# A change to a kernel

A Trainium2 kernel in raw Bass. Each change is traced through the code before it is run; then its result is given, and at the end why.

## The inputs

From the reference program:

~~~python
D_MODEL = 1024
BATCH = 1
SEQ = 1024
DEPTH = 2
DEC_BATCH = 8
DEC_SEQ = 1
PAST_LEN = 4096
PAGE_SIZE = 128
N_EVEN = (DEPTH + 1) // 2
N_ODD = DEPTH // 2
A_HEADS = 4
A_DK = 128
A_DV = 128
A_QK = A_HEADS * A_DK
A_WIDTH = A_HEADS * A_DV
A_CONV_CH = 2 * A_QK + A_WIDTH
CONV_W = 4
DELTA_CHUNK = 64
B_HEADS = 8
B_KV = 2
B_HPG = B_HEADS // B_KV
B_DH = 64
B_WIDTH = B_HEADS * B_DH
N_BRANCH = 3
B_KV_COLS = N_BRANCH * 2 * B_KV * B_DH
CMP_BLK = 32
SEL_BLK = 64
SEL_TOPK = 16
WINDOW = 512
SEL_QBLK = 64
WIN_QBLK = 128
B_SCALE = B_DH ** -0.5
EVEN_SIZES = (A_CONV_CH, A_HEADS, A_HEADS, A_WIDTH, B_WIDTH, B_KV_COLS, B_HEADS * N_BRANCH)
EVEN_IN = A_CONV_CH + 2 * A_HEADS + A_WIDTH + B_WIDTH + B_KV_COLS + B_HEADS * N_BRANCH
C_HEADS = 4
C_DK = 128
C_DV = 256
C_QK = C_HEADS * C_DK
C_WIDTH = C_HEADS * C_DV
C_LOWRANK = 16
GLA_TAU = 16.0
GLA_CHUNK = 16
ODD_SIZES = (C_QK, C_QK, C_WIDTH, C_LOWRANK, C_WIDTH)
ODD_IN = 2 * C_QK + 2 * C_WIDTH + C_LOWRANK
NEG = -1e30
~~~

The reference program's inputs, by name, type and shape:

~~~text
x_prompt: float32 [1, 1024, 1024]
x_sample: float32 [8, 1, 1024]
cache_nsa_kv: float32 [320, 1, 128, 4, 2, 64]
state_nsa_win: float32 [1, 8, 512, 2, 2, 64]
state_delta_conv: float32 [1, 8, 3, 1536]
state_delta_S: float32 [1, 8, 4, 128, 128]
state_gla_S: float32 [1, 8, 4, 128, 256]
page_table: int32 [8, 32]
w_in_even: float32 [1, 1024, 3360]
conv_w_delta: float32 [1, 4, 1536]
delta_A_log: float32 [1, 4]
delta_dt_bias: float32 [1, 4]
delta_norm_g: float32 [1, 128]
w_out_even: float32 [1, 1024, 1024]
w_in_odd: float32 [1, 1024, 3088]
w_gla_gate2: float32 [1, 16, 512]
b_gla_gate2: float32 [1, 512]
gla_norm_g: float32 [1, 256]
w_out_odd: float32 [1, 1024, 1024]
w_ffn_gate: float32 [2, 1024, 2816]
w_ffn_up: float32 [2, 1024, 2816]
w_ffn_down: float32 [2, 2816, 1024]
ln_g: float32 [2, 2, 1024]
ln_b: float32 [2, 2, 1024]
~~~

## The kernel

This version passes the check below. Parts that the changes do not touch are left out, as marked.

~~~python
import math
from contextlib import ExitStack, contextmanager
import numpy as np
import concourse.bass as bass
from concourse import mybir
from concourse.alu_op_type import AluOpType as ALU
ACT = mybir.ActivationFunctionType
F32 = mybir.dt.float32
I32 = mybir.dt.int32
F32R = mybir.dt.float32r
AX = mybir.AxisListType
P = 128
# ... lines 13 to 15 left out
TT = T // P
NS = 8
# ... lines 18 to 23 left out
NEG = -1e30
# ... lines 25 to 31 left out
NSMALL = 96
OR_, OQ, OK, OV, OG1 = 0, 8, 12, 16, 24
LEVELS = 7
SMALL_LEVELS = 5
def constants():
    i = np.arange(P)
    ident = np.eye(P, dtype=np.float32)
    level = np.zeros((P, LEVELS, P), np.float32)
# ... lines 40 to 43 left out
    own32 = i[:, None] // 32 * 32 + np.arange(32)[None, :]
    small = [np.take_along_axis(level[:, lv], own32, 1) for lv in range(SMALL_LEVELS)]
    level = np.concatenate(small + [level[:, lv] for lv in range(SMALL_LEVELS, LEVELS)]
                           + [np.take_along_axis(ident, own32, 1)], 1)
    upper = (i[:, None] <= i[None, :]).astype(np.float32)
    causal = np.where(i[None, :] <= i[:, None], 0, NEG).astype(np.float32)
    oldest = np.where(i[None, :] > i[:, None], 0, NEG).astype(np.float32)
    qpos = (np.arange(TT) * P)[None, :, None] + i[:, None, None]
    ok = (np.arange(32)[None, None, :] + 1) * 32 <= qpos + 1
    cmp_add = np.where(ok, 0, NEG).astype(np.float32).reshape(P, -1)
    cmp_one = ok.astype(np.float32).reshape(P, -1)
    pool = np.where(i[:, None] // 32 == np.arange(32)[None, :], 1 / 32, 0).astype(np.float32)
    rowsel = np.zeros((NSMALL, 8, P), np.float32)
    for h in range(HEADS):
        rowsel[R_BETA + h, h] = 1
        rowsel[R_G + h, 4 + h] = 1
    sh = np.arange(64)
    group = ((sh[:, None] // 8 == sh[None, :] // 8) & (sh[:, None] % 8 // 4 == sh[None, :] % 8 // 4)).astype(np.float32)
    own = (np.arange(8)[:, None] == sh[None, :] // 8).astype(np.float32)
# ... lines 63 to 68 stand in the diff
    }
class Res:
    pass
@contextmanager
def phase(nc):
    with nc.cleanup_on_exit():
        with ExitStack() as ctx:
            yield ctx
# ... lines 77 to 86 left out
class Ring:
# ... lines 88 to 98 left out
    def split_first(self, pool):
        for u in range(2):
# ... lines 101 to 103 left out
            pool.tensor_tensor(self.lo[:, u], self.raw[:, u], self.hi[:, u].bitcast(F32), ALU.subtract)
def load_phase(nc, r, ring):
    with phase(nc) as ctx:
# ... lines 107 to 146 left out
        def _(v):
# ... lines 148 to 151 left out
            for n, (_, rows) in enumerate(tiles):
                for half in range(2):
                    v.wait_ge(x_rounded, 2 * n + 1 + half)
                    v.tensor_tensor(r.Xl[:, 4 * half:4 * half + 4, n * P:n * P + rows],
                                    r.ps[:, n % 2 * 2 + half, :].rearrange("p (k t) -> p k t", k=4)[:, :, 0:rows],
                                    r.Xh[:, 4 * half:4 * half + 4, n * P:n * P + rows].bitcast(F32),
                                    ALU.subtract).then_inc(x_kept, 1)
# ... lines 159 to 178 left out
def split_weights(pool, r, w_in, w_split, raw, hi, lo, steps, per, first=0):
    if first:
        pool.sem_inc(w_split, 4)
    ones = r.ones[:].unsqueeze(1).to_broadcast([P, raw.shape[2], P])
    with pool.Fori(first, steps // 2) as i:
        for u in range(2):
# ... lines 185 to 187 left out
            pool.tensor_tensor(lo[:, u], raw[:, u], hi[:, u].bitcast(F32), ALU.subtract).then_inc(w_split, 1)
def project_even_phase(nc, r, name, chunks, load, out, small, ring):
    total = chunks[-1][1]
    flat = out[:].rearrange("p k n -> p (k n)")
    with phase(nc) as ctx:
# ... lines 193 to 222 left out
        def _(pool):
# ... lines 224 to 229 left out
            pool.tensor_tensor(lo[:, 0], raw[:, 0], hi[:, 0].bitcast(F32), ALU.subtract).then_inc(w_split, 1)
# ... lines 231 to 301 left out
class Norm:
    def __init__(self, nc, tag, ln, rows, low):
        self.ln, self.rows, self.low = ln, rows, low
        (self.totalled, self.mean_ready, self.centred, self.squared, self.halved, self.folded, self.var_ready,
         self.logged, self.rstd_ready, self.scaled, self.rounded, self.low_ready) = [
            nc.alloc_semaphore(tag + s) for s in (
                "_totalled", "_mean_ready", "_centred", "_squared", "_halved", "_folded", "_var_ready", "_logged",
                "_rstd_ready", "_scaled", "_rounded", "_low_ready")]
def chain_phase(nc, r, layer, tag, lay, load_out, reload, odd=None):
# ... lines 311 to 321 left out
    with phase(nc) as ctx:
# ... lines 323 to 353 left out
        rows_in, row_mean, row_centred, row_squared, row_logged, row_rstd, row_shaped, row_settled = [
            nc.alloc_semaphore(f"{tag}_{name}") for name in
# ... lines 356 to 368 left out
        def _(sp):
# ... lines 370 to 418 left out
            if not odd:
                for dst, src in ((g_row, r.ln_g_rows), (b_row, r.ln_b_rows)):
                    sp.dma_start(dst[:], src[2 * layer + 1:2 * layer + 2, :].to_broadcast([P, D])).then_inc(rows_in, 16)
# ... lines 422 to 427 left out
        def _(pool):
            def split(w_in, need, w_split, n, whi, wraw, wlo):
# ... lines 430 to 432 left out
                pool.tensor_tensor(wlo, wraw, whi.bitcast(F32), ALU.subtract).then_inc(w_split, 1)
# ... lines 434 to 779 left out
        def _(v):
# ... lines 781 to 797 left out
            def centre(nm, c):
                v.wait_ge(nm.mean_ready, c + 1)
                v.tensor_tensor(r.X[:, :, cols(c)], r.X[:, :, cols(c)],
                                r.ps[:, 6, 0:CW].unsqueeze(1).to_broadcast([P, KD, CW]),
                                ALU.subtract).then_inc(nm.centred, 1)
# ... lines 803 to 808 left out
            def low(nm, c):
                for k in range(KD):
                    v.wait_ge(nm.rounded, KD * c + k + 1)
                    v.scalar_tensor_tensor(out=nm.low[:, k, cols(c)], in0=nm.rows[:, k, cols(c)],
                                           scalar=r.lnb[:, nm.ln * KD + k:nm.ln * KD + k + 1],
                                           in1=r.Xh[:, k, cols(c)].bitcast(F32), op0=ALU.add,
                                           op1=ALU.subtract).then_inc(nm.low_ready, 1)
# ... lines 816 to 824 left out
            for k in range(KD):
                v.wait_ge(h_rounded, k + 1)
                v.tensor_tensor(H8lo[:, k, :], H8[:, k, :], h_hi[:, k, :].bitcast(F32), ALU.subtract).then_inc(h_split, 1)
# ... lines 828 to 869 left out
            def split_f(k):
                v.wait_ge(f_rounded, k + 1)
                v.tensor_tensor(Flo[:, k, :], F[:, k, :], f_hi[:, k % KH, :].bitcast(F32),
                                ALU.subtract).then_inc(f_split, 1)
# ... lines 874 to 987 left out
def rows_gates_phase(nc, r):
    S = r.H[:, SMALL, :]
    B, G, C, Z = slice(R_BETA, R_BETA + 4), slice(R_G, R_G + 4), slice(R_NSA, R_NSA + 24), slice(0, NSMALL)
    R = 64
    win = r.state_nsa_win[0].rearrange("b (j p) c g d -> b p j c (g d)", p=P)
    with phase(nc) as ctx:
        def sb(name, shape):
            return ctx.enter_context(nc.sbuf_tensor("rg_" + name, shape, F32))
# ... lines 996 to 999 left out
        (rows_turned, rows_kept, half_kept, stored, q_zero, q_spread, k_turned, kt_kept, win_scored, sw_kept,
         tables_set, ones_kept, par_in, beta_exped, nsa_exped, rate_ready, z_ready, abs_ready, abs_exped, abs_logged,
         one_added, gates_ready, softplus_ready, g_ready, g_summed, tok_turned, tok_kept) = [
            nc.alloc_semaphore("rg_" + s) for s in
# ... lines 1004 to 1130 left out
        def _(v):
# ... lines 1132 to 1170 left out
            v.wait_ge(ones_kept, 2)
            v.tensor_tensor_scan(S[G, 0:T], keep[G, :], z[G, 0:T], 0.0, ALU.mult, ALU.add)
            v.tensor_copy(S[G, T:N], z[G, T:N]).then_inc(g_summed, 1)
            for n in range(7, 11):
                rows(n)
            v.wait_ge(win_scored, NS)
            v.tensor_copy(r.SW[:, 0:512], r.ps[0:R, 6, :]).then_inc(sw_kept, 1)
            v.wait_ge(tok_turned, 1)
# ... lines 1179 to 1185 stand in the diff
    cache = r.cache.rearrange("n e t c g d -> (n e) t (c g d)")
    n_pool = r.cache.shape[0]
    H4 = range(HEADS)
    def sel_groups(t):
        bl = list(range(t + 1))
        return [bl[s:s + 4] for s in range(0, len(bl), 4)]
    def win_groups(t):
        bl = [None] + list(range(max(0, t - 4), t + 1))
# ... lines 1194 to 1196 left out
    for t, g in UNITS[:NU]:
        first.append(first[-1] + len(sel_groups(t)) + len(win_groups(t)))
    GT = first[-1]
    with phase(nc) as ctx:
        def sb(name, shape, dt=F32):
            return ctx.enter_context(nc.sbuf_tensor("ec_" + name, shape, dt))
# ... lines 1203 to 1221 left out
        tables = room((SMALL_LEVELS + 1) * 32 + (LEVELS - SMALL_LEVELS) * P)
        n32, nfull = SMALL_LEVELS * 32, (LEVELS - SMALL_LEVELS) * P
        level32 = tables[:, 0:n32].rearrange("p (l n) -> p l n", n=32)
        level = tables[:, n32:n32 + nfull].rearrange("p (l n) -> p l n", n=P)
        ident32 = tables[:, n32 + nfull:n32 + nfull + 32].unsqueeze(1).to_broadcast([P, 4, 32])
        A32, D32, DT32, PS32 = [room(4, 32) for _ in range(4)]
        key_tile = lambda name, at_: nc.alloc_sbuf_tensor_at("ec_" + name, [P, T], F32R, offset=r.h_base + at_ * N * 4)
        q_tiles = lambda name, offset: nc.alloc_sbuf_tensor_at("ec_" + name, [P, 2, P], F32R, offset=offset)
        KSEL = [key_tile("ksel0", SMALL), key_tile("ksel1", K_SEL)]
        KWIN = [sb("kwin0", [P, T], F32R), key_tile("kwin1", K_WIN)]
        am = room(8 * P)
        sel_high = nc.alloc_sbuf_tensor_at("ec_sel_high", [P, T], F32R, offset=r.x_base + (at[0] - 8 * P) * 4)
        QQ = [q_tiles("q0", r.x_base + at[0] * 4), q_tiles("q1", r.h_base + (V_WIN * N + 6 * P) * 4)]
        room(2 * P)
# ... lines 1236 to 1242 stand in the diff
        SQ = sb("sq", [P, 8, P])
        RN, win_high = ctx.enter_context(twin(nc, "ec_rn", [P, 8, P]))
        win_high = win_high[:].rearrange("p h n -> p (h n)")
        QT, KTd, VT, GB, BB, DL, DLB, EG, QG, QK, KE, S = [
            sb(n, [P, 4, P]) for n in ("qt", "kt", "vt", "gb", "bb", "dl", "dlb", "eg", "qg", "qk", "kd", "s")]
        AM = am.rearrange("p (u h n) -> p u h n", u=2, h=4)
        AM32 = am[:, 0:2 * P].rearrange("p (u h n) -> p u h n", u=2, h=4)
        AT, Dm, DT, PS, KBG, RO = BB, QT, KTd, DLB, VT, GB
        WT, VB, VN, OS = SQ[:, 0:4, :], SQ[:, 4:8, :], RN[:, 0:4, :], RN[:, 4:8, :]
        tk, e4, bg = sb("tk", [P, 12]), sb("e4", [P, 8]), sb("bg", [P, 4])
        (tables_in, means_ready, vcb_turned, vcb_kept, q_ready, sel_scored, win_scored, sel_masked, win_masked,
         sel_top, win_top, sel_exped, win_exped, sel_coef, win_coef, sel_scaled, win_scaled, turned, kept, o_ready,
         o_kept, cmp_weighed) = [nc.alloc_semaphore("ec_" + s) for s in
                    ("tables_in", "means_ready", "vcb_turned", "vcb_kept", "q_ready", "sel_scored", "win_scored",
                     "sel_masked", "win_masked", "sel_top", "win_top", "sel_exped", "win_exped", "sel_coef",
# ... lines 1258 to 1269 stand in the diff
                     "s_ready", "chunk_done", "stored")]
        q_zero, q_spread, k_turned, kt_kept, pooled, mean_kept, sc_ready, sc_kept, sc_stored = [
            nc.alloc_semaphore("es_" + s) for s in
            ("q_zero", "q_spread", "k_turned", "kt_kept", "pooled", "mean_kept", "sc_ready", "sc_kept", "sc_stored")]
        mean_stored = [nc.alloc_semaphore(f"es_mean_stored{u}") for u in range(2)]
        v_packed = [nc.alloc_semaphore(f"es_v_packed{u}") for u in range(2)]
        shifted = nc.alloc_semaphore("es_shifted")
        k_rounded, k_lowered, k_ready, kc_rounded, kc_ready, q_rounded = [nc.alloc_semaphore("ec_" + s) for s in (
# ... lines 1278 to 1297 left out
        def raw_q(i, pos, rows):
            t = ORDER[pos % TT]
            return flat[rows, bass.ds(i * N + (pos // TT * N + Q_B * N + t * P), P)]
        def spans(t):
            lo = max(0, t - 4) * P
            return lo, (t + 1) * P
        @block.sync
# ... lines 1305 to 1311 stand in the diff
                c, s = divmod(n, NS)
                if n >= 2:
                    sp.wait_ge(k_turned, n - 1)
                for j in range(PGRP):
                    at_ = s * PAGES + c * PGRP + j
                    page = sp.value_load(r.pages[0:1, at_:at_ + 1], min_val=0, max_val=n_pool - 1)
                    sp.dma_start(KP[s % 2][:, j, :],
# ... lines 1319 to 1325 left out
                    sp.dma_start(r.sc_means[s, c * PGRP + j], means[32 * j:32 * j + 4, s % 2, :]
                                 ).then_inc(mean_stored[s % 2], 16)
            def store_scores(pair):
                c, p = divmod(pair, NS // 2)
                sp.wait_ge(sc_kept, pair + 2)
                for q in range(2):
                    s = 2 * p + q
# ... lines 1333 to 1347 stand in the diff
            sp.dma_start(r.o_dS_p[0, 0].rearrange("h d e -> d h e"), S[:]).then_inc(stored, 16)
            sp.wait_ge(stored, 16)
            sp.wait_ge(sc_stored, 32 * (TT * NS // 2) + 16)
            sp.wait_ge(shifted, 16)
            for u in range(2):
                sp.wait_ge(mean_stored[u], 64 * (TT * NS // 2) + 64)
# ... lines 1354 to 1360 stand in the diff
                if lv < SMALL_LEVELS:
                    pool.tensor_tensor(AM32[:, lv % 2], A32, level32[:, lv, :].unsqueeze(1).to_broadcast([P, 4, 32]),
                                       ALU.mult).then_inc(am_ready, 1)
                else:
                    pool.tensor_tensor(AM[:, lv % 2], AT[:],
                                       level[:, lv - SMALL_LEVELS, :].unsqueeze(1).to_broadcast([P, 4, P]),
                                       ALU.mult).then_inc(am_ready, 1)
            pool.wait_ge(tables_in, 128)
            with pool.Fori(0, TT) as c:
                cols = bass.ds(c * P, P)
                pool.wait_ge(uw_ready, c + 1)
                pool.wait_ge(tables_in, 128)
                pool.tensor_copy(VT[:], r.H[:, V_A:V_A + 4, cols]).then_inc(v_copied, 1)
                pool.wait_ge(rn_ready, c + 1)
                pool.wait_ge(tables_in, 128)
# ... lines 1376 to 1383 stand in the diff
                pool.wait_ge(a32_ready, c + 1)
                masked(c, 0)
                pool.wait_ge(am_ready, c * LEVELS + 1)
                pool.tensor_tensor(DT32, ident32, AM32[:, 0], ALU.subtract).then_inc(dt_updated, 1)
                masked(c, 1)
                pool.memset(Dm[:], 0.0)
                pool.memset(DT[:], 0.0).then_inc(cleared, 1)
# ... lines 1391 to 1393 left out
                pool.wait_ge(at_ready, c + 1)
# ... lines 1395 to 1401 left out
        def _(pe):
# ... lines 1403 to 1405 left out
            def scores_sel(i, j):
                t, g = UNITS[j]
                lo, hi = spans(t)
                pe.wait_ge(q_ready, i * NU + (j + 1))
                pe.wait_ge(sel_exped, i * NU + (j + 1))
                for s in range(0, hi, 512):
                    e = min(hi, s + 512)
                    mm = score(s_sel[:, s:e], g, KSEL[g][:, s:e])
                mm.then_inc(sel_scored, 1)
# ... lines 1415 to 1422 stand in the diff
                score(s_win[:, 640:672], g, KCMP[g][:]).then_inc(win_scored, 1)
            def turn_sel(i, j, n):
                t, g = UNITS[j]
                if n >= len(sel_groups(t)):
                    return
                pe.wait_ge(sel_scaled, i * NU + (j + 1))
                pe.wait_ge(kept, i * GT + (first[j] + n + 1))
# ... lines 1430 to 1432 left out
            def turn_win(i, j, n):
                t, g = UNITS[j]
                if n >= len(win_groups(t)):
                    return
                lo = max(0, t - 4)
                pe.wait_ge(win_scaled, i * NU + (j + 1))
                pe.wait_ge(kept, i * GT + (first[j] + len(sel_groups(t)) + n + 1))
                for q, b in enumerate(win_groups(t)[n]):
                    src = Pcmp[:] if b is None else Pwin[:, (b - lo) * P:(b - lo + 1) * P]
                    mm = pe.transpose(r.ps[:, 4, q * P:(q + 1) * P], src, r.ident[:])
# ... lines 1443 to 1448 stand in the diff
                        half = slice(64 * h, 64 * h + 64)
                        pe.matmul(O[half, :], r.VR[:, b, half], PTs[h][:, b, :], start=(b == 0), stop=False)
            def values_win(i, j):
                t, g = UNITS[j]
                pe.wait_ge(kept, i * GT + (first[j + 1] + 1))
                win = [b for grp in win_groups(t) for b in grp]
                for n, b in enumerate(win):
# ... lines 1456 to 1463 left out
            def pages_mean(c, s):
# ... lines 1465 to 1469 left out
                for j in range(PGRP):
                    mm = pe.matmul(r.ps[32 * j:32 * j + 32, 5, 0:2 * P], pool32[:], KP[s % 2][:, j, 0:2 * P],
# ... lines 1472 to 1495 left out
            def delta(c, k):
# ... lines 1497 to 1501 left out
                elif k == 1:
                    pe.wait_ge(tk_ready, c + 1)
                    pe.wait_ge(logged, c + 1)
                    for b, at_ in ((6, 4), (7, 0)):
                        for h in H4:
                            mm = pe.matmul(bank(b)[:, h, :], tk[:, at_ + h:at_ + h + 1].to_broadcast([P, P]),
                                           r.ident[:], start=True, stop=True)
                    mm.then_inc(rows_ready, 1)
                elif k == 2:
# ... lines 1511 to 1514 left out
                    pe.wait_ge(qk_ready, c + 1)
                    for h in H4:
                        mm = pe.transpose(bank(7)[:, h, :], KTd[:, h, :], r.ident[:])
                    mm.then_inc(kv_turned, 1)
                elif k == 3:
                    pe.wait_ge(kdv_ready, c + 1)
                    pe.wait_ge(kbg_ready, c + 1)
                    each(6, KTd, KTd)
                    each(7, KTd, QT).then_inc(kk_ready, 1)
                elif k == 4:
                    pe.wait_ge(am_ready, c * LEVELS + 1)
                    pe.wait_ge(at_ready, c + 1)
# ... lines 1527 to 1554 left out
                elif k == 18:
# ... lines 1556 to 1561 left out
                    pe.wait_ge(qg_ready, c + 1)
# ... lines 1563 to 1578 left out
            pe.wait_ge(vcb_kept, 1)
            pe.wait_ge(q_spread, 1)
            pe.wait_ge(tables_in, 128)
            pe.sem_inc(turned, 1)
            pe.sem_inc(o_ready, 1)
            pe.sem_inc(uw_ready, 1)
            pe.sem_inc(ws_ready, 1)
            pe.wait_ge(k_ready, 1)
# ... lines 1587 to 1592 stand in the diff
                    for u in range(HALF):
# ... lines 1594 to 1605 stand in the diff
                            values_sel(i, j)
                            turn_win(i, j, 1)
                            delta(c, step(3 * u + 2))
                            pages_turn(c, u)
                            values_win(i, j)
                            pages_score(c, u)
                        else:
                            turn_win(i, j, 0)
# ... lines 1614 to 1617 left out
        def _(act):
            act.preload_act_table_set("natural_log_exp_and_others")
            def exp_sel(i, j):
                t, g = UNITS[j]
                s, hi = j % 2, spans(t)[1]
                if j:
                    act.wait_ge(turned, i * GT + (first[j - 1] + len(sel_groups(UNITS[j - 1][0])) + 1))
                act.wait_ge(sel_top, i * NU + (j + 1))
                act.activation(Psel[:, 0:hi], s_sel[:, 0:hi], ACT.Exp, bias=ntop[:, s, 1:2],
                               accum_out=den[:, s, 1:2]).then_inc(sel_exped, 1)
            def exp_win(i, j):
                t, g = UNITS[j]
                s, w = j % 2, spans(t)[1] - spans(t)[0]
                act.wait_ge(turned, i * GT + (first[j] + 1))
                act.wait_ge(win_top, i * NU + (j + 1))
                act.activation(Pcmp[:, 0:32], s_win[:, 640:672], ACT.Exp, bias=ntop[:, s, 0:1],
                               accum_out=den[:, s, 0:1])
                act.activation(Pwin[:, 0:w], s_win[:, 0:w], ACT.Exp, bias=ntop[:, s, 2:3],
                               accum_out=den[:, s, 2:3]).then_inc(win_exped, 1)
# ... lines 1637 to 1659 left out
            def values_scaled(c):
                act.wait_ge(decay_ready, c + 1)
                act.wait_ge(kv_turned, c + 1)
                for h in H4:
                    act.activation(VB[:, h, :], bank(6)[:, h, :], ACT.Copy, scale=tk[:, h:h + 1])
            def keys_scaled(c):
                act.wait_ge(kbg_ready, c + 1)
                for h in H4:
                    mm = act.activation(KE[:, h, :], bank(7)[:, h, :], ACT.Copy, scale=e4[:, 4 + h:5 + h])
                mm.then_inc(kdv_ready, 1)
            def delta(c, k):
# ... lines 1671 to 1676 left out
                elif k == 1:
                    act.wait_ge(decay_in, c + 1)
                    act.activation(DL[:], DL[:], ACT.Exp)
                    act.activation(EG[:], GB[:], ACT.Exp)
                    act.activation(e4[:], tk[:, 4:12], ACT.Exp).then_inc(decay_ready, 1)
# ... lines 1682 to 1715 left out
            act.sem_inc(win_exped, 1)
            act.sem_inc(kept, 1)
            act.wait_ge(tables_in, 128)
            exp_sel(0, 0)
            with act.Fori(0, TT // 2) as i:
                for half in range(2):
                    c = i * 2 + half
                    for u in range(HALF):
# ... lines 1724 to 1737 stand in the diff
                            delta(c, step(3 * u + 1))
# ... lines 1739 to 1745 stand in the diff
                        pages_kept(c, u)
                        if u == 0:
                            delta(c, 1)
        @block.vector
        def _(v):
            def lower_q(i, j):
                pos, g = j // 2 + 1, j % 2
                own_ = slice(64 * g, 64 * g + 64)
                v.wait_ge(q_rounded, i * NU + (j + 3))
                v.scalar_tensor_tensor(out=QQ[g][own_, 1, :], in0=raw_q(i, pos, own_), scalar=0.125,
                                       in1=QQ[g][own_, 0, :].bitcast(F32), op0=ALU.mult,
                                       op1=ALU.subtract).then_inc(q_ready, 1)
# ... lines 1758 to 1769 left out
            for n, (high, tile0, tile1, raw) in enumerate(((sel_high[:], KSEL[0], KSEL[1], K_SEL),
                                                           (win_high, KWIN[0], KWIN[1], K_WIN))):
                v.wait_ge(k_rounded, 2 * n + 1)
                v.tensor_tensor(tile0[64:128, :], r.H[0:64, raw, 0:T], tile0[0:64, :].bitcast(F32),
                                ALU.subtract).then_inc(k_lowered, 1)
                v.wait_ge(k_lowered, 2 * n + 1)
                v.wait_ge(k_rounded, 2 * n + 2)
                v.tensor_tensor(tile1[0:64, :], r.H[64:128, raw, 0:T], high[64:128, :].bitcast(F32),
                                ALU.subtract).then_inc(k_lowered, 1)
# ... lines 1779 to 1786 left out
            for g in range(2):
                rows = slice(64 * g, 64 * g + 64)
                mm = v.tensor_tensor(KCMP[g][64 - 64 * g:128 - 64 * g, :], kcb[rows, :], KCMP[g][rows, :].bitcast(F32),
                                     ALU.subtract)
# ... lines 1791 to 1799 left out
            v.sem_inc(o_kept, 1)
# ... lines 1801 to 1807 left out
            def fetch(i, pos):
                t = ORDER[pos % TT]
# ... lines 1810 to 1814 left out
            def max_sel(i, j):
                t, g = UNITS[j]
                s, hi = j % 2, spans(t)[1]
                v.wait_ge(sel_scored, i * NU + (j + 1))
                v.tensor_tensor(s_sel[:, hi - P:hi], s_sel[:, hi - P:hi], causal[:], ALU.add).then_inc(sel_masked, 1)
                v.wait_ge(sel_masked, i * NU + (j + 1))
                v.tensor_reduce(ntop[:, s, 1:2], s_sel[:, 0:hi], AX.X, ALU.max, negate=True).then_inc(sel_top, 1)
            def max_win(i, j):
                t, g = UNITS[j]
                lo, hi = spans(t)
                s, w = j % 2, hi - lo
                v.wait_ge(win_scored, i * NU + (j + 2))
                v.tensor_tensor(s_win[:, w - P:w], s_win[:, w - P:w], causal[:], ALU.add)
                if t >= 4:
                    v.tensor_tensor(s_win[:, 0:P], s_win[:, 0:P], oldest[:], ALU.add)
                v.tensor_tensor(s_win[:, 640:672], s_win[:, 640:672], cmp_add[:, t, :], ALU.add).then_inc(win_masked, 1)
                v.wait_ge(win_masked, i * NU + (j + 1))
                v.tensor_reduce(ntop[:, s, 0:1], s_win[:, 640:672], AX.X, ALU.max, negate=True)
                v.tensor_reduce(ntop[:, s, 2:3], s_win[:, 0:w], AX.X, ALU.max, negate=True).then_inc(win_top, 1)
            def weigh_sel(i, j):
                t, g = UNITS[j]
                s, hi, pos = j % 2, spans(t)[1], j // 2
                v.wait_ge(sel_exped, i * NU + (j + 2))
                v.reciprocal(coef[:, s, 1:2], den[:, s, 1:2]).then_inc(sel_coef, 1)
                v.wait_ge(sel_coef, i * NU + (j + 1))
                v.tensor_scalar(Psel[:, 0:hi], Psel[:, 0:hi], coef[:, s, 1:2], gates[:, pos % 2, g, 1:2], ALU.mult,
                                ALU.mult).then_inc(sel_scaled, 1)
            def weigh_win(i, j):
                t, g = UNITS[j]
                s, w, pos = j % 2, spans(t)[1] - spans(t)[0], j // 2
                v.wait_ge(win_exped, i * NU + (j + 2))
                v.reciprocal(coef[:, s, 0:3:2], den[:, s, 0:3:2]).then_inc(win_coef, 1)
                v.wait_ge(win_coef, i * NU + (j + 1))
# ... lines 1848 to 1856 left out
            def evict(i, j):
                t, g = UNITS[j]
                v.wait_ge(o_ready, i * TT + (j // 2 + 2))
                v.tensor_scalar(flat[:, bass.ds(i * N + (Q_B * N + t * P), P)], O, 1.0, None, ALU.mult).then_inc(o_kept, 1)
# ... lines 1861 to 1868 left out
            def begin(c):
                v.tensor_copy(tk[:, 0:4], r.tok[:, bass.ds(c, 1), R_BETA:R_BETA + 4].squeeze(1))
                v.tensor_copy(tk[:, 4:8], r.tok[:, bass.ds(c, 1), R_G:R_G + 4].squeeze(1)).then_inc(tk_ready, 1)
            def delta(c, k):
                if k == 1:
                    v.wait_ge(rows_ready, c + 1)
                    v.wait_ge(chunk_done, c + 1)
                    v.tensor_copy(GB[:], bank(6))
# ... lines 1877 to 1883 stand in the diff
                    v.tensor_tensor(bg[:], tk[:, 0:4], e4[:, 0:4], ALU.mult).then_inc(bg_ready, 1)
                    v.wait_ge(bg_ready, c + 1)
                    v.wait_ge(kv_turned, c + 1)
                    for h in H4:
                        mm = v.tensor_scalar(KBG[:, h, :], bank(7)[:, h, :], bg[:, h:h + 1], None, ALU.mult)
                    mm.then_inc(kbg_ready, 1)
                elif k == 3:
                    v.wait_ge(dlb_ready, c + 1)
                    v.wait_ge(kk_ready, c + 1)
# ... lines 1893 to 1896 left out
                    v.tensor_tensor(AT[:], bank(6), DLB[:], ALU.mult).then_inc(at_ready, 1)
                    v.tensor_tensor(QK[:], bank(7), DL[:], ALU.mult).then_inc(qk_kept, 1)
                elif k == 4:
                    v.wait_ge(qg_ready, c + 1)
                    v.wait_ge(p_ready, c * LEVELS + 1)
                    v.tensor_tensor(D32, ident32, bank32(6), ALU.subtract).then_inc(d_updated, 1)
                elif 6 <= k <= 16 and k % 2 == 0:
# ... lines 1904 to 1906 left out
                    if lv < LEVELS - 1:
                        v.wait_ge(d_ready, c * (LEVELS - 2) + lv)
                        if lv < SMALL_LEVELS - 1:
                            mm = v.tensor_tensor(D32, D32, bank32(d_bank(lv)), ALU.subtract)
                        elif lv == SMALL_LEVELS - 1:
                            for g in range(4):
                                at_ = slice(32 * g, 32 * g + 32)
                                mm = v.tensor_tensor(own(Dm, g), D32[at_], bank32(d_bank(lv))[at_], ALU.subtract)
                        else:
                            mm = v.tensor_tensor(Dm[:], Dm[:], bank(d_bank(lv)), ALU.subtract)
                        mm.then_inc(d_updated, 1)
                    v.wait_ge(dt_ready, c * (LEVELS - 1) + lv)
                    if lv < SMALL_LEVELS - 1:
                        mm = v.tensor_tensor(DT32, DT32, bank32(p_bank(lv)), ALU.subtract)
                    elif lv == SMALL_LEVELS - 1:
                        for g in range(4):
                            at_ = slice(32 * g, 32 * g + 32)
                            mm = v.tensor_tensor(own(DT, g), DT32[at_], bank32(p_bank(lv))[at_], ALU.subtract)
                    else:
                        mm = v.tensor_tensor(DT[:], DT[:], bank(p_bank(lv)), ALU.subtract)
# ... lines 1927 to 1934 left out
                                                    in1=bank(7)[:, h, :], op0=ALU.mult, op1=ALU.add)
                    mm.then_inc(s_ready, 1)
                elif k == 20:
                    v.wait_ge(ro_ready, c + 1)
                    v.scalar_tensor_tensor(out=RO[:], in0=bank(6), scalar=ng[:, 0:1], in1=RO[:], op0=ALU.mult,
                                           op1=ALU.mult).then_inc(o_scaled, 1)
            for pos in range(2):
# ... lines 1942 to 1947 stand in the diff
                    c = i * 2 + half
                    for u in range(HALF):
                        j = half * HALF + u
                        if u == 0:
                            begin(c)
                        if j and j % 2 == 0:
                            evict(i, j - 1)
                        if u % 2 == 0 and u:
# ... lines 1956 to 1962 stand in the diff
                        if u == 1:
# ... lines 1964 to 1970 stand in the diff
                            delta(c, step(3 * u + 2))
                        weigh_sel(i, j + 1)
                        if j % 2:
                            fetch(i, (j - 1) // 2 + 2)
                        if u == 0:
                            delta(c, 1)
                        elif u % 2 or u == 6:
# ... lines 1978 to 1980 left out
                evict(i, NU - 1)
                scores_kept(i * 2 + 1, HALF - 1)
def gla_phase(nc, r, first):
# ... lines 1984 to 1996 left out
    with phase(nc) as ctx:
        def sb(name, shape):
            return ctx.enter_context(nc.sbuf_tensor("gl_" + name, shape, F32))
# ... lines 2000 to 2002 left out
        ATT, RO, OS, S = sb("att", [P, 4, P]), sb("ro", [P, 4, P]), sb("os", [P, 8, P]), sb("s", [P, 4, GV])
        upper, keep16 = sb("upper", [P, P]), sb("keep16", [P, P])
# ... lines 2005 to 2045 left out
        def wide(small, n):
            return small.unsqueeze(3).to_broadcast([P, 4, small.shape[2], n])
# ... lines 2048 to 2052 left out
        def _(sp):
            sp.dma_start(g2, r.w_g2).then_inc(gate_in, 16)
            sp.dma_start(b2[:], r.b_g2).then_inc(gate_in, 16)
            sp.dma_start(upper[:], r.c_upper).then_inc(upper_in, 16)
# ... lines 2057 to 2059 left out
            def load_row(s):
                sp.dma_start(VB[s % 2], r.v_rows[s:s + 1, :].to_broadcast([P, 4 * GV])).then_inc(vb_in[s % 2], 16)
# ... lines 2062 to 2087 left out
        def _(pool):
# ... lines 2089 to 2130 left out
            for c in range(TT - 1):
# ... lines 2132 to 2136 left out
                if c == TT - 3:
# ... lines 2138 to 2140 left out
                    pool.tensor_tensor(first_lo[:], first_raw[:], first_hi[:].bitcast(F32), ALU.subtract)
# ... lines 2142 to 2354 left out
        def _(v):
            v.memset(S[:], 0.0).then_inc(s_ready, 1)
            v.memset(V[:], 0.0).then_inc(v_zero, 1)
            def log_gates(c):
# ... lines 2359 to 2364 left out
                for u in range(2):
                    v.wait_ge(logged, 2 * c + u + 1)
                    la = r.LA[:, 2 * u:2 * u + 2, gate_cols(c)]
                    mm = v.tensor_tensor(la, la, az[u], ALU.subtract)
# ... lines 2369 to 2403 left out
            def mask(n):
# ... lines 2405 to 2407 left out
                v.tensor_tensor(ATT[:], bank(3), upper[:].unsqueeze(1).to_broadcast([P, 4, P]), ALU.mult).then_inc(att_kept, 1)
# ... lines 2409 to 2473 left out
def sample_even_phase(nc, r, first):
    R = 64
# ... lines 2476 to 2480 left out
    S = x[:, 0:NS * 512].rearrange("p (s h e) -> p s h e", s=NS, h=4)
# ... lines 2482 to 2493 left out
    with phase(nc) as ctx:
        def sb(name, shape):
            return ctx.enter_context(nc.sbuf_tensor("se_" + name, shape, F32))
        VP = [sb(f"vp{u}", [P, PAGES + PGRP, P]) for u in range(2)]
        VP += [FLAT[:, u * SLOT:(u + 1) * SLOT].rearrange("p (n e) -> p n e", e=P) for u in range(2)]
        pick, rowsel, ng = sb("pick", [NS, NS, P]), sb("rowsel", [NSMALL, 8, P]), sb("ng", [P, 1])
# ... lines 2500 to 2540 left out
        def _(sp):
            rows_of = r.sc_means.rearrange("s p b e -> (p b) s e")
            sp.dma_start(rowsel[:].rearrange("p l n -> p (l n)"), r.c_rowsel).then_inc(rowsel_in, 16)
# ... lines 2544 to 2549 left out
            sp.dma_start(ng[:], r.delta_ng).then_inc(ng_in, 16)
# ... lines 2551 to 2565 left out
        def _(pool):
# ... lines 2567 to 2573 left out
            pool.tensor_tensor(first_lo[:], first_raw[:], first_hi[:].bitcast(F32), ALU.subtract)
# ... lines 2575 to 2708 left out
        def _(v):
# ... lines 2710 to 2720 left out
            v.memset(choice[:], NEG).then_inc(choice_set, 1)
# ... lines 2722 to 2738 left out
            v.tensor_tensor(vn[:], vn[:], turned[:, :, 0:NS], ALU.subtract).then_inc(delta_ready, 1)
# ... lines 2740 to 2744 left out
            v.memset(SW[:, 0:1], NEG)
# ... lines 2746 to 2749 left out
            v.tensor_tensor(G24[:], r.ps[0:R, 5, 32:56].rearrange("p (h b) -> p h b", b=3),
                            headrow[:].unsqueeze(2).to_broadcast([R, 8, 3]), ALU.mult).then_inc(new_kept, 1)
# ... lines 2752 to 2773 left out
            v.tensor_scalar(mask[:], choice[:, 0:64], -2e38, NEG, ALU.is_gt, ALU.mult).then_inc(masked, 1)
            v.wait_ge(masked, 1)
            sv = SC[:, 0:PAST].rearrange("p (b n) -> p b n", n=64)
            v.tensor_tensor(sv, sv, mask[:].unsqueeze(2).to_broadcast([R, 64, 64]), ALU.add).then_inc(sc_masked, 1)
# ... lines 2778 to 2802 left out
            v.scalar_tensor_tensor(out=o[:], in0=o[:], scalar=ng[:, 0:1], in1=ro[:], op0=ALU.mult,
                                   op1=ALU.mult).then_inc(o_scaled, 1)
            v.wait_ge(pn_summed, 1)
            v.tensor_tensor(pn[:], r.ps[0:NS, 6, 256:256 + 2 * R].rearrange("p (j q) -> p j q", j=2),
                            own[:].unsqueeze(1).to_broadcast([NS, 2, R]), ALU.mult).then_inc(pn_ready, 1)
# ... lines 2808 to 2817 left out
def build(nc, a, outs):
    r = Res()
    (r.o_y_p, r.o_y_s, r.o_rows_p, r.o_win_p, r.o_conv_p, r.o_dS_p, r.o_gS_p, r.o_rows_s, r.o_win_s, r.o_conv_s,
     r.o_dS_s, r.o_gS_s) = outs
    r.x_prompt, r.x_sample = a["x_prompt"], a["x_sample"]
    r.cache, r.state_nsa_win, r.state_delta_conv = a["cache_nsa_kv"], a["state_nsa_win"], a["state_delta_conv"]
    r.state_delta_S, r.state_gla_S, r.page_table = a["state_delta_S"], a["state_gla_S"], a["page_table"]
    r.dt_bias, r.A_log = a["delta_dt_bias"], a["delta_A_log"]
# ... lines 2826 to 2832 stand in the diff
    r.v_rows = nc.dram_tensor("v_rows", [NS, 4 * GV], F32, kind="Internal").ap()
    r.sc_spilled = nc.dram_tensor("sc_spilled", [NS * 8, PAGES * P], F32, kind="Internal").ap()
    r.v_packed = nc.dram_tensor("v_packed", [NS, P, PAGES, P], F32, kind="Internal").ap()
    r.sc_means = nc.dram_tensor("sc_means", [NS, PAGES, 4, 2 * P], F32, kind="Internal").ap()
    r.w_ffn_gate, r.w_ffn_up, r.w_ffn_down = a["w_ffn_gate"], a["w_ffn_up"], a["w_ffn_down"]
    with ExitStack() as ctx:
        def sb(name, shape, dt=F32):
            return ctx.enter_context(nc.sbuf_tensor(name, shape, dt))
        r.x_base = -(-nc.sbuf_base // 32) * 32
        r.X, r.Xh = ctx.enter_context(twin(nc, "X", [P, KD, N]))
        r.ps = ctx.enter_context(nc.psum_tensor("ps", [P, 8, 512], F32))
# ... lines 2844 to 2927 left out
def per_partition(v):
    v = np.asarray(v)
    return v.reshape(-1, P).T
def kernel(**inputs):
# ... lines 2932 to 2935 left out
    for name in ("ln_g", "ln_b"):
        inputs[name + "_rows"] = np.asarray(inputs[name]).reshape(4, D)
    for name in ("ln_g", "ln_b", "conv_w_delta", "delta_norm_g", "gla_norm_g", "b_gla_gate2"):
        inputs[name] = per_partition(inputs[name])
    for name in ("delta_A_log", "delta_dt_bias"):
        inputs[name] = np.asarray(inputs[name]).T
    for name, arr in [(n, inputs[n]) for n in _INS + _ROWS] + list(constants().items()):
        arr = np.ascontiguousarray(arr)
# ... lines 2944 to 2948 left out
    return tuple(result.results[0][f"out_{i}"] for i in range(len(_OUTS)))
~~~

## The check

Each version is built for the chip and then run in the instruction-level simulator with its race detector on. The run must end, and the outputs must be finite and agree with the reference within bounds. A version can fail by a data race, a semaphore race, a deadlock, NaN or inf, wrong values, a read of memory that it has not written, or a refusal by the build. The simulator fills memory that was never written with NaN and refuses most reads of bytes that still belong to an earlier tile.

## Change 1, to the kernel above

~~~diff
--- before.py
+++ after.py
@@ -63,6 +63,7 @@
     headrow = (np.arange(8)[None, :] == sh[:, None] % 8).astype(np.float32)
     pick = np.repeat(np.eye(8, dtype=np.float32), P, axis=1)
     return {
+        "c_decay": np.where(i[:, None] <= i[None, :], 0, NEG).astype(np.float32),
         "c_ident": ident, "c_level": level, "c_upper": upper, "c_causal": causal, "c_oldest": oldest,
         "c_cmp_add": cmp_add, "c_cmp_one": cmp_one, "c_pool": pool, "c_rowsel": rowsel.reshape(NSMALL, -1),
         "c_group": group, "c_own": own, "c_headrow": headrow, "c_pick": pick,
@@ -1179,7 +1180,7 @@
             v.tensor_copy(r.tok[:, 0:5, :].rearrange("p n c -> p (n c)"), r.ps[:, 7, 0:5 * NSMALL]).then_inc(tok_kept, 1)
 def even_core_phase(nc, r):
     flat = r.H[:].rearrange("p k n -> p (k n)")
-    ORDER = tuple(range(TT))
+    ORDER = (0, 7, 1, 6, 2, 5, 3, 4)
     UNITS = [(t, g) for t in ORDER for g in range(2)]
     NU = len(UNITS)
     HALF = NU // 2
@@ -1236,7 +1237,7 @@
         KCMP = [nc.alloc_sbuf_tensor_at(f"ec_kcmp{g}", [P, 32], F32R, offset=r.x_base + (at[0] + 32 * g) * 4)
                 for g in range(2)]
         room(64)
-        upper, pool32, ng = sb("upper", [P, P]), sb("pool32", [P, 32]), sb("ng", [P, 1])
+        decay_mask, pool32, ng = sb("decay_mask", [P, P]), sb("pool32", [P, 32]), sb("ng", [P, 1])
         ones128, eps128 = sb("ones128", [P, P]), sb("eps128", [P, 1])
         SCs, means = sb("sc_stage", [64, 512]), sb("means", [P, 2, 2 * P])
         Q32 = sb("q32", [P, NS, 32])
@@ -1258,12 +1259,12 @@
                      "win_coef", "sel_scaled", "win_scaled", "turned", "kept", "o_ready", "o_kept",
                      "cmp_weighed")]
         (squared, sums_ready, logged, rn_ready, tk_ready, rows_ready, gb_kept, v_copied, qk_ready, decay_in,
-         decay_ready, dl_masked, dlb_ready, qg_ready, bg_ready, kv_turned, kdv_ready, kbg_ready, kk_ready, at_ready,
+         decay_ready, dlb_ready, qg_ready, bg_ready, kv_turned, kdv_ready, kbg_ready, kk_ready, at_ready,
          qk_kept, am_ready, p_ready, p_kept, d_ready, dt_ready, d_updated, dt_updated, uw_ready, wt_kept, ws_ready,
          vn_ready, od_ready, ds_ready, o_squared, o_summed, o_logged, ro_ready, o_scaled, s_ready, chunk_done,
          stored) = [nc.alloc_semaphore("ed_" + s) for s in
                     ("squared", "sums_ready", "logged", "rn_ready", "tk_ready", "rows_ready", "gb_kept", "v_copied",
-                     "qk_ready", "decay_in", "decay_ready", "dl_masked", "dlb_ready", "qg_ready", "bg_ready",
+                     "qk_ready", "decay_in", "decay_ready", "dlb_ready", "qg_ready", "bg_ready",
                      "kv_turned", "kdv_ready", "kbg_ready", "kk_ready", "at_ready", "qk_kept", "am_ready", "p_ready",
                      "p_kept", "d_ready", "dt_ready", "d_updated", "dt_updated", "uw_ready", "wt_kept", "ws_ready",
                      "vn_ready", "od_ready", "ds_ready", "o_squared", "o_summed", "o_logged", "ro_ready", "o_scaled",
@@ -1305,7 +1306,7 @@
         def _(sp):
             for dst, src in ((causal[:], r.c_causal), (oldest[:], r.c_oldest),
                              (cmp_add[:].rearrange("p t c -> p (t c)"), r.c_cmp_add), (cmp_one[:], r.c_cmp_one[:, 0:32]),
-                             (tables, r.c_level), (upper[:], r.c_upper),
+                             (tables, r.c_level), (decay_mask[:], r.c_decay),
                              (ng[:], r.delta_ng), (pool32[:], r.c_pool)):
                 sp.dma_start(dst, src).then_inc(tables_in, 16)
             def load_pages(n):
@@ -1333,15 +1334,15 @@
                     sp.dma_start(r.sc_spilled[8 * s:8 * s + 8, c * 512:(c + 1) * 512],
                                  SCs[32 * q:32 * q + 8, :]).then_inc(sc_stored, 16)
             for n in range(TT * NS):
+                if n >= 4 and n % 2 == 0:
+                    store_scores((n - 4) // 2)
                 load_pages(n)
                 if n == 8:
                     sp.dma_start(r.o_conv_s[0][:, 0:2, :], r.state_delta_conv[0][:, 1:3, :]).then_inc(shifted, 16)
                 if n >= 2:
                     store_means(n - 2)
-                if n >= 4 and n % 2 == 0:
-                    store_scores((n - 4) // 2)
+            store_scores(TT * NS // 2 - 2)
             store_means(TT * NS - 2)
-            store_scores(TT * NS // 2 - 2)
             store_means(TT * NS - 1)
             store_scores(TT * NS // 2 - 1)
             sp.wait_ge(s_ready, TT + 1)
@@ -1354,7 +1355,6 @@
                 sp.wait_ge(v_packed[u], 64 * (TT * NS // 2))
         @block.gpsimd
         def _(pool):
-            upper4 = upper[:].unsqueeze(1).to_broadcast([P, 4, P])
             def masked(c, lv):
                 if lv >= 2:
                     pool.wait_ge(p_ready, c * LEVELS + (lv - 1))
@@ -1376,8 +1376,6 @@
                 pool.tensor_tensor(QT[:], r.H[:, Q_A:Q_A + 4, cols], RN[:, 0:4, :], ALU.mult)
                 pool.tensor_tensor(KTd[:], r.H[:, K_A:K_A + 4, cols], RN[:, 4:8, :], ALU.mult).then_inc(qk_ready, 1)
                 pool.wait_ge(decay_ready, c + 1)
-                pool.tensor_tensor(DL[:], DL[:], upper4, ALU.mult).then_inc(dl_masked, 1)
-                pool.wait_ge(dl_masked, c + 1)
                 pool.tensor_tensor(DLB[:], DL[:], BB[:], ALU.mult).then_inc(dlb_ready, 1)
                 pool.wait_ge(qk_ready, c + 1)
                 pool.tensor_tensor(QG[:], QT[:], EG[:], ALU.mult).then_inc(qg_ready, 1)
@@ -1415,8 +1413,8 @@
             def scores_win(i, j):
                 t, g = UNITS[j]
                 lo, hi = spans(t)
+                pe.wait_ge(q_ready, i * NU + (j + 1))
                 pe.wait_ge(win_exped, i * NU + (j + 1))
-                pe.wait_ge(o_kept, i * TT + (j // 2 + 1))
                 for s in range(0, hi - lo, 512):
                     e = min(hi - lo, s + 512)
                     score(s_win[:, s:e], g, KWIN[g][:, lo + s:lo + e])
@@ -1443,6 +1441,7 @@
                 mm.then_inc(turned, 1)
             def values_sel(i, j):
                 t, g = UNITS[j]
+                pe.wait_ge(o_kept, i * TT + (j // 2 + 1))
                 pe.wait_ge(kept, i * GT + (first[j] + len(sel_groups(t)) + 1))
                 for b in range(t + 1):
                     for h in range(2):
@@ -1587,6 +1586,7 @@
             scores_sel(0, 0)
             pe.wait_ge(k_ready, 2)
             pe.wait_ge(kc_ready, 1)
+            scores_win(0, 0)
             with pe.Fori(0, TT // 2) as i:
                 for half in range(2):
                     c = i * 2 + half
@@ -1594,12 +1594,12 @@
                         j = half * HALF + u
                         if u % 2 == 0:
                             delta(c, step(3 * u))
-                        scores_win(i, j)
+                        scores_sel(i, j + 1)
                         turn_sel(i, j, 0)
                         delta(c, step(3 * u + 1 - u % 2))
                         turn_sel(i, j, 1)
                         pages_mean(c, u)
-                        scores_sel(i, j + 1)
+                        scores_win(i, j + 1)
                         if u % 2:
                             delta(c, step(3 * u + 1))
                             turn_win(i, j, 0)
@@ -1724,14 +1724,15 @@
                         j = half * HALF + u
                         if u == 0:
                             begin(c)
+                        exp_win(i, j)
                         if u % 2 == 0:
                             delta(c, step(3 * u))
                         keep_sel(i, j, 0)
-                        exp_win(i, j)
                         round_q(i, j)
                         if u > 1:
                             delta(c, step(3 * u + 1 - u % 2))
                         keep_sel(i, j, 1)
+                        exp_sel(i, j + 1)
                         if u == 1:
                             values_scaled(c)
                         if u % 2:
@@ -1739,7 +1740,6 @@
                         keep_win(i, j, 0)
                         if u == 1:
                             keys_scaled(c)
-                        exp_sel(i, j + 1)
                         keep_win(i, j, 1)
                         if u:
                             delta(c, step(3 * u + 2))
@@ -1877,7 +1877,8 @@
                     v.tensor_copy(BB[:], bank(7)).then_inc(gb_kept, 1)
                     v.wait_ge(gb_kept, c + 1)
                     for h in H4:
-                        v.tensor_scalar(DL[:, h, :], GB[:, h, :], tk[:, 4 + h:5 + h], 0.0, ALU.subtract, ALU.min)
+                        v.scalar_tensor_tensor(out=DL[:, h, :], in0=GB[:, h, :], scalar=tk[:, 4 + h:5 + h],
+                                               in1=decay_mask[:], op0=ALU.subtract, op1=ALU.min)
                     v.tensor_tensor(tk[:, 8:12], GB[:, :, P - 1], tk[:, 4:8], ALU.subtract).then_inc(decay_in, 1)
                 elif k == 2:
                     v.wait_ge(decay_ready, c + 1)
@@ -1942,6 +1943,7 @@
                 t = ORDER[pos]
                 v.tensor_copy(gates[:, pos, :, :], gate_view[:, t, :, 0, :])
             max_sel(0, 0)
+            max_win(0, 0)
             weigh_sel(0, 0)
             with v.Fori(0, TT // 2) as i:
                 for half in range(2):
@@ -1956,7 +1958,7 @@
                             scores_kept(c, u - 1)
                         if u % 2 == 0:
                             delta(c, step(3 * u))
-                        max_win(i, j)
+                        max_sel(i, j + 1)
                         if u > 1:
                             delta(c, step(3 * u + 1 - u % 2))
                         weigh_win(i, j)
@@ -1964,7 +1966,7 @@
                             delta(c, 2)
                         lower_q(i, j)
                         pages_kept(c, u)
-                        max_sel(i, j + 1)
+                        max_win(i, j + 1)
                         if u % 2:
                             delta(c, step(3 * u + 1))
                         elif u < 6:
@@ -2826,7 +2828,7 @@
     r.conv_w, r.delta_ng = a["conv_w_delta"], a["delta_norm_g"]
     r.ln_g_rows, r.ln_b_rows = a["ln_g_rows"], a["ln_b_rows"]
     r.c_causal, r.c_oldest, r.c_cmp_add, r.c_cmp_one = a["c_causal"], a["c_oldest"], a["c_cmp_add"], a["c_cmp_one"]
-    r.c_level, r.c_upper, r.c_rowsel = a["c_level"], a["c_upper"], a["c_rowsel"]
+    r.c_level, r.c_upper, r.c_rowsel, r.c_decay = a["c_level"], a["c_upper"], a["c_rowsel"], a["c_decay"]
     r.c_pick, r.gla_ng, r.b_g2, r.w_g2 = a["c_pick"], a["gla_norm_g"], a["b_gla_gate2"], a["w_gla_gate2"][0]
     r.c_pool, r.c_group, r.c_own, r.c_headrow = a["c_pool"], a["c_group"], a["c_own"], a["c_headrow"]
     r.x_spilled = nc.dram_tensor("x_spilled", [P, KD, N], F32, kind="Internal").ap()
~~~

### Trace

1. Hunks in order.
- `c_decay` is a new constant, 0 on and above the diagonal and NEG below. It is bound to `r.c_decay` and loaded into `decay_mask`, which takes the place of `upper`.
- `ORDER` becomes (0, 7, 1, 6, 2, 5, 3, 4).
- `dl_masked` goes, with its Pool multiply and wait. `DL` is now clamped by `scalar_tensor_tensor`.
- On SP, `store_scores` moves ahead of `load_pages`.
- On PE, `scores_win` loses its `o_kept` wait and gains a `q_ready` wait. `values_sel` gains the `o_kept` wait. `scores_win` runs one unit ahead, with (0, 0) issued before the loop.
- On ACT, `exp_win(i, j)` and `exp_sel(i, j + 1)` move earlier.
- On DVE, `max_win(0, 0)` is issued before the loop; `max_sel(i, j + 1)` and `max_win(i, j + 1)` change places.

2. Decay mask. `in0=GB`, `in1=decay_mask[:]` and the output are SBUF at partition 0, with a [P,1] scalar, which is legal on DVE. The result is min(diff, 0 or -1e30); Exp gives 0 below the diagonal, as the multiply by `upper` did. `tables_in` still counts eight loads, 128. The DVE's own wait on it is in left-out lines, but `max_sel(0, 0)` already reads `causal` from the same group before any `delta`. Pool's `DLB` product waits `decay_ready`, which follows the Exp on `DL`. DVE's `QK` product waits `dlb_ready`. No Pool write of `DL` remains to be ordered. Closed.

3. SP order. At n=4, `store_scores(0)` waits `sc_kept` 2, pair 0, which needs pages 0 and 1 only, loaded at n=0 and 1. Means 0 and 1 were stored at n=2 and 3. A middle trip, n=32: pair 14 needs pages 28 and 29, already loaded. At the end pair 30 needs pages 60 and 61; mean 59 was stored at n=61. No cycle arises from these lines. The tail still stores every pair and every mean once.

4. Counts of the shifted window pipeline. `act.sem_inc(win_exped, 1)` lets `scores_win(0, 0)` pass its wait for 1. In trip j=0, `scores_win(0, 1)` waits `win_exped` 2, which `exp_win(0, 0)` supplies at the head of ACT's trip; that needs `win_top` 1 from the pre-loop `max_win(0, 0)`. Trip j=7: `scores_win(8)` waits 9, supplied by `exp_win(7)`. At j=15, `scores_win(i, 16)` waits i*16+17 and `max_win` waits `win_scored` i*16+18: one more than the prints add, as `max_win`'s j+2 already needed for j=0, so an unseen initial increment supplies it. `UNITS[16]` is already indexed by `scores_sel(i, j + 1)`. No deadlock is seen.

5. Does the earlier scoring overwrite live SBUF? `ntop` slot j%2 is rewritten by `max_win(j+2)`, which waits on scores gated by `exp_win(j+1)`. `den` slot j%2 is rewritten by `exp_win(j+2)`, after `win_top` from a `max_win(j+2)` that DVE issues after `weigh_win(j)`. `QQ[g]` is rewritten by `round_q(i, j)` after `exp_win(i, j)` on ACT, so `scores_win(j)` has finished reading it. `exp_sel(i, j + 1)` waits for all of `turn_sel(j)` through `turned`, and both `keep_sel` calls precede it. These close on those waits.

6. PSUM: in which bank does `O` lie? Its definition is left out, so it is placed by elimination. `s_sel` runs to 1024 columns at t=7, two full banks. `turn_win` fills bank 4, 512 columns. `delta` uses whole banks 6 and 7. Bank 5 takes `pages_mean`; four transposed 128-column pages and 512-column scores also need a whole bank, and bank 5 is the only one free for them. `s_win` takes 672 columns, one full bank and 160 columns of a second. `O`, [128, 128], fits only in the rest of that second bank. Accumulation agrees: `values_sel` and `values_win` have `turn_win`, `delta` and `pages_turn` between them, so `O` cannot sit in a bank where those set start flags, since the Trainium skill's PSUM page says such a matmul clears the bits of the whole bank.

7. Old protection. `scores_win` waited `o_kept`, so PE did not write `s_win` while `evict` read `O`; and `values_sel(j)` came after `exp_win(j)` had consumed `s_win` and before `scores_win(j+1)`. The two tenants of the bank alternated.

8. New order, trip j=1. PE issues `scores_win(0, 2)`, then `turn_win(1, 0)`, then `values_sel(0, 1)`, which writes `O`. DVE, once `win_scored` arrives, runs `max_win(0, 2)`: it adds `cmp_add` into `s_win[:, 640:672]` and reduces it. Does anything in `values_sel` wait for that? It waits `o_kept` 1 (the initial `sem_inc`) and `kept`. `turn_win(1, 0)` waits `win_scaled` 2, from `weigh_win(1)`, which DVE issues before `max_win(2)`. `keep_win(1, 0)` on ACT precedes `exp_win(2)`. No printed wait places `values_sel(1)` after `max_win(2)` or `exp_win(2)`.

9. Second place, trip j=2. `evict(0, 1)` reads `O` on DVE. PE's `scores_win(0, 3)` waits `q_ready` 4 and `win_exped` 4, both met by DVE work of trip 1 (`lower_q(1)`, `max_win(2)` followed by `exp_win(2)`), which precedes the evict. The removed `o_kept` wait was the direct guard. A hidden `delta` wait might order it by chance; `values_sel` in step 8 has no such line printed. The Trainium skill's PSUM page makes two engines on one bank and quadrant a collision even at disjoint columns.

10. Weighing. Decay mask, SP order and counts hold. The moved `o_kept` wait guards `O`'s bytes but no longer keeps PE away from the bank that DVE and ACT are using. The bank is inferred, not printed, which leaves some room for a pass. The forecast is an unordered access to a shared PSUM bank, first at `values_sel(0, 1)` against `max_win(0, 2)`.

Verdict before the run: it fails with a data race (chance of passing: 36 in 100).

### Result

The version failed with a data race.

~~~text
PsumBankConflict: PSUM bank conflict (core 0): DVE READ(ps) and the earlier PE WRITE(ps) both use PSUM bank 3, partitions 0-31, and nothing orders them: the earlier instruction is PE instruction #2203 and engine DVE is only synchronized with PE instructions through #2200.
Prior Instruction I-7092 :  PE Matmult wait:S[ec_kept]>=R[PE_tmp_7081] out=[dt.float32@ps_set+1696:[[4096, 64], [1, 128]]] in=[dt.float32@X_set:[[8256, 128], [1, 128]], dt.float32@VR_set:[[2048, 128], [1, 64]]] start_tensor_calc=True stop_tensor_calc=False tile_size=(128, 64) tile_position=(0, 0) 
Current Instruction I-9694 : DVE TensorTensor wait:S[ec_win_scored]>=R[DVE_tmp_9678] out=[dt.float32@ps_set+1536:[[4096, 128], [1, 128]]] in=[dt.float32@ps_set+1536:[[4096, 128], [1, 128]], dt.float32@ec_causal_set:[[128, 128], [1, 128]]] op=AluOpType.add 
~~~

## Trying a fix

Step 8 found this fault. PE #2203 (I-7092, offset 1696, bank 3 column 160) is the `O` write of `values_sel(0, 1)`; DVE I-9694 (offset 1536) is the `causal` add of `max_win(0, 2)`, where w is 640. Step 9's `evict` pairing needs the same alternation restored.

~~~diff
--- before.py
+++ after.py
@@ -1416,4 +1416,5 @@
                 pe.wait_ge(q_ready, i * NU + (j + 1))
                 pe.wait_ge(win_exped, i * NU + (j + 1))
+                pe.wait_ge(o_kept, i * TT + (j // 2 + 1))
                 for s in range(0, hi - lo, 512):
                     e = min(hi - lo, s + 512)
@@ -1600,5 +1601,6 @@
                         turn_sel(i, j, 1)
                         pages_mean(c, u)
-                        scores_win(i, j + 1)
+                        if j % 2 == 0:
+                            scores_win(i, j + 1)
                         if u % 2:
                             delta(c, step(3 * u + 1))
@@ -1610,4 +1612,5 @@
                             values_win(i, j)
                             pages_score(c, u)
+                            scores_win(i, j + 1)
                         else:
                             turn_win(i, j, 0)
@@ -1955,4 +1958,5 @@
                         if j and j % 2 == 0:
                             evict(i, j - 1)
+                            max_win(i, j)
                         if u % 2 == 0 and u:
                             scores_kept(c, u - 1)
@@ -1967,5 +1971,6 @@
                         lower_q(i, j)
                         pages_kept(c, u)
-                        max_win(i, j + 1)
+                        if j % 2 == 0:
+                            max_win(i, j + 1)
                         if u % 2:
                             delta(c, step(3 * u + 1))
@@ -1983,4 +1988,5 @@
                 evict(i, NU - 1)
                 scores_kept(i * 2 + 1, HALF - 1)
+                max_win(i, NU)
 def gla_phase(nc, r, first):
     H4 = range(HEADS)
~~~

An even unit's window is now scored after the previous pair's `values_win` and `evict`, and its `max_win` follows that `evict`. Odd units stay ahead. For unit 2 the wait is `o_kept` 2; for unit 16 it is i*TT+9, supplied by `evict(i, NU - 1)`. Each unit keeps one score and one maximum. The risk is a cycle through left-out delta or page waits, or another fault so far hidden; the printed orders show none, so a pass is likely. Chance of passing: 82 in 100.

The patched version failed with a data race.

~~~text
RaceCondition: Single-core race (core 0)
WRITE(H0) without proper synchronization with prior op READ(H0) which is DVE instruction #1569, but this WRITE is only synchronized with DVE instructions through #1565.
Prior Instruction I-10497 : DVE TensorScalarPtr out=[dt.float32r@ec_q0_1492_set+128:[[256, 64], [1, 128]]] in=[dt.float32@H0_set:R[DVE_tmp_10502][[27864, 64], [1, 128]], 0.125, dt.float32@ec_q0_1492_set:[[256, 64], [1, 128]]] op0=AluOpType.mult reverse0=False op1=AluOpType.subtract reverse1=False apply_transpose=False is_tensor_scalar_addr=False is_scalar_tensor_tensor=True is_tensor_tensor_scan=False negate_second_output=False  update:S[ec_q_ready]++1
[cut]
~~~

### A second try, on top of the first

The first fault is gone and another that it hid now shows. The prior access, DVE #1569, is the `g == 0` read of `raw_q` in `lower_q`; the writer is cut off, but its DVE knowledge ends at #1565. The change put `max_sel(i, j + 1)` before `lower_q(i, j)`, so `exp_sel(i, j + 1)`, released by `sel_top`, no longer follows that read. At j=14, pos 8 reads one row past i; at i=3 that is row `Q_B` + 4, where `Psel` likely lies, so `exp_sel(3, 15)` is likely the writer. Only the three operations of `weigh_win` need lie between the `sel_top` reduction and the read, which fits four numbers. `lower_q` must precede `max_sel` again, for both g. A `q_ready` wait would rest on a left-out count.

~~~diff
--- before.py
+++ after.py
@@ -1963,4 +1963,5 @@
                         if u % 2 == 0:
                             delta(c, step(3 * u))
+                        lower_q(i, j)
                         max_sel(i, j + 1)
                         if u > 1:
@@ -1969,5 +1970,4 @@
                         if u == 1:
                             delta(c, 2)
-                        lower_q(i, j)
                         pages_kept(c, u)
                         if j % 2 == 0:
~~~

`sel_top` now comes after the read of `lower_q(i, j)`, as before the change, so `exp_sel(i, j + 1)` is ordered behind it. No count changes. `lower_q` waits for `round_q(i, j)`, which ACT reaches after `exp_win(i, j)` and `keep_sel(i, j, 0)`; those need only earlier DVE work, so no cycle is printed. The risk is that the cut writer is another instruction, or that a further hidden race appears. Chance of passing: 79 in 100.

The patched version passed the check.

The pass confirms that the two patches together leave neither conflict; the patched version was not run on a chip. The bank patch cures by order and gives up scoring an even unit's window ahead. Moving `lower_q` restores its old place before `max_sel`, which now waits for `round_q(i, j)` too. Neither is proven alone for the whole kernel. The second try also counted too little in front of `round_q(i, j)`: for even `u` ACT's `delta(c, step(3 * u))` stands before it, and `keep_sel` needs PE's turns as well as DVE work. Parts of those lines are left out, so the pass, and not the printed orders alone, shows that no cycle arises. That `Psel` lies in that row is a guess at left-out lines, and so is "the three operations of `weigh_win`": its tail is left out, and `delta(c, step(3 * u + 1 - u % 2))` also lies between.

## Why change 1 failed

Two rules decide. The first is on the Trainium skill's PSUM page: two engines on one bank and quadrant collide even at disjoint columns. There the chip raises `PSUM_COLLISION` and reads mostly return wrong data, so an actual overlap harms a chip run. Before the change, `turn_win`'s wait on `win_scaled` put `values_sel(i, j)` behind `max_win(i, j)` and `exp_win(i, j)`, and the `o_kept` wait held the next scores behind `evict`.

The second is that a semaphore orders only the work issued before its increment. Before the change `lower_q(i, j)` stood before `max_sel(i, j + 1)`, so `sel_top` covered its read of `raw_q` for `exp_sel(i, j + 1)`. The change put the increment ahead of the read. The second run bears this order out; which instruction wrote, and over which bytes, is only inferred. If it was `exp_sel(3, 15)`, the read prefetches for unit 16 of the last trip, which no printed turn or value uses, so that race would likely have left the outputs as they were.

The trace in hindsight. Step 8 decided the first fault: it named `values_sel(0, 1)` against `max_win(0, 2)`, though it singled out the `cmp_add` add where the message shows the causal add of the same call. Step 6 placed `O` by elimination because its definition is left out; 1696 = 1024+672 settles that placement.

Step 4's extra `win_scored` increment rests on a left-out line; the `j + 2` wait of `max_win` in the starting kernel, which passed, supports it.

Step 9's second place, `evict(0, 1)` against `scores_win(0, 3)`, was not reported. In the patched version `scores_win` waits `o_kept` again.

Step 5 missed the second fault. It called `exp_sel(i, j + 1)` closed on `turned` and the two `keep_sel` calls, and left out the reads of `lower_q` that `sel_top` had covered; if `exp_sel` is the writer, as is likely, that closing is false.

To carry over. When a producer is moved one unit ahead, list every tenant of each PSUM bank and quadrant that it and its readers touch. Check that the waits, taken together, still order every pair of accesses there by two different engines, even where the columns are disjoint. Then check which earlier reads its semaphore used to cover, including a prefetch that runs past the last row.
